# A change to a kernel

A Trainium2 kernel in raw Bass. Each change is traced through the code before it is run; then its result is given, and at the end why.

## The inputs

From the reference program:

~~~python
D_MODEL = 1024
BATCH = 1
SEQ = 2048
DEPTH = 2
DEC_BATCH = 8
DEC_SEQ = 16
PAST_LEN = 256
CHUNK = 64
N_A_LAYERS = DEPTH // 2
N_B_LAYERS = DEPTH - N_A_LAYERS
CONV_WIDTH = 3
D_CONV = D_MODEL
N_HEADS = 16
HEAD_DIM = 64
D_ATTN = N_HEADS * HEAD_DIM
Q_BLOCK = 128
EPS = 1e-6
kernel_name = "yoco_shortconv_stickbreaking_step"
_drawn_inputs = setup_inputs
def setup_inputs(seed: int = 0) -> dict:
    key = jax.random.key(seed)
    ks = jax.random.split(key, 20)
    f32 = jnp.float32
    nrm = lambda k, shape, s: jax.random.normal(k, shape, f32) * s
    return {
        "x_prompt": nrm(ks[0], (BATCH, SEQ, D_MODEL), 1.0),
        "x_sample": nrm(ks[1], (DEC_BATCH, DEC_SEQ, D_MODEL), 1.0),
        "state_conv": nrm(ks[2], (N_A_LAYERS, DEC_BATCH, CONV_WIDTH - 1, D_CONV), 1.0),
        "cache_k": nrm(ks[3], (DEC_BATCH, PAST_LEN, N_HEADS, HEAD_DIM), 1.0),
        "cache_v": nrm(ks[4], (DEC_BATCH, PAST_LEN, N_HEADS, HEAD_DIM), 1.0),
        "a_norm_pre": 1.0 + nrm(ks[5], (N_A_LAYERS, D_MODEL), 0.02),
        "a_w_in": nrm(ks[6], (N_A_LAYERS, D_MODEL, 4 * D_CONV), D_MODEL ** -0.5),
        "a_conv_w": nrm(ks[7], (N_A_LAYERS, CONV_WIDTH, D_CONV), CONV_WIDTH ** -0.5),
        "a_w_out": nrm(ks[8], (N_A_LAYERS, D_CONV, D_MODEL), D_CONV ** -0.5),
        "a_norm_post": 1.0 + nrm(ks[9], (N_A_LAYERS, D_MODEL), 0.02),
        "kv_norm": 1.0 + nrm(ks[10], (D_MODEL,), 0.02),
        "w_k": nrm(ks[11], (D_MODEL, D_ATTN), D_MODEL ** -0.5),
        "w_v": nrm(ks[12], (D_MODEL, D_ATTN), D_MODEL ** -0.5),
        "b_norm_pre": 1.0 + nrm(ks[13], (N_B_LAYERS, D_MODEL), 0.02),
        "b_w_in": nrm(ks[14], (N_B_LAYERS, D_MODEL, 2 * D_ATTN), D_MODEL ** -0.5),
        "b_w_out": nrm(ks[15], (N_B_LAYERS, D_ATTN, D_MODEL), D_ATTN ** -0.5),
        "b_norm_post": 1.0 + nrm(ks[16], (N_B_LAYERS, D_MODEL), 0.02),
    }
def setup_inputs(seed=0):
    import zlib
    import numpy as np
    out = dict(_drawn_inputs(seed))
    spreads = {}
    factors = {'a_norm_post': 3.278, 'kv_norm': 2.886, 'b_norm_pre': 4.149, 'b_norm_post': 4.945}
    for name, (base, spread) in spreads.items():
        noise = np.random.default_rng([zlib.crc32(name.encode()), seed]).standard_normal(out[name].shape)
        drawn = base * np.exp(spread * noise) if base else spread * noise
        out[name] = __import__('jax').numpy.asarray(drawn.astype(out[name].dtype))
    for name, factor in factors.items():
        out[name] = (out[name] * factor).astype(out[name].dtype)
    return out
~~~

## The kernel

This version passes the check below. Parts that the changes do not touch are left out, as marked.

~~~python
import concourse.bass as bass
from concourse import mybir
from contextlib import ExitStack
import itertools
import numpy as np
F32 = mybir.dt.float32
F32R = mybir.dt.float32r
ALU = mybir.AluOpType
ACT = mybir.ActivationFunctionType
P = 128
D = 1024
KT = D // P
SEQ = 2048
NB, NQ = 8, 16
T = SEQ + NB * NQ
NT = T // P
PAST = 256
H, HD = 16, 64
SCALE = HD ** -0.5
EPS = 1e-6
CW = 3
GROUPS = [(0, 512), (512, 512), (1024, 384), (1408, 384), (1792, 384)]
NG = len(GROUPS)
QT = SEQ // P
QG = 4
NGQ = QT // QG
MASKED = -1e30
def nothing(*_):
    pass
def token_tiles(eng, first, second, third=nothing, slots=2):
    def step(j, k):
        at = lambda k: (j + k // slots, k % slots)
# ... lines 33 to 50 left out
def apart(eng, passed):
    eng.sem_inc(passed, 1)
# ... lines 53 to 55 left out
def make_tools(nc, ctx):
    def sb(name, shape, dt=F32):
        return ctx.enter_context(nc.sbuf_tensor(name, shape, dt))
    def pb(name, shape):
        return ctx.enter_context(nc.psum_tensor(name, shape, F32))
    sems = []
    def sem(name):
        sems.append(nc.alloc_semaphore(name))
        return sems[-1]
    def give_back():
        nc.clear_and_free_semaphores(sems)
        nc.all_engine_barrier()
    ctx.callback(give_back)
# ... lines 69 to 75 stand in the diff
        x_in = sb("n_x", [P, S, D])
        xs = sb("n_xs", [P, S, D])
        junk = sb("n_junk", [P, D])
        ss = sb("n_ss", [P, S])
# ... lines 80 to 85 left out
        eps_set, ident_loaded, consts_loaded = sem("n_eps_set"), sem("n_ident_loaded"), sem("n_consts_loaded")
        raw_loaded, gain_loaded, next_loaded = sem2("n_raw_loaded"), sem("n_gain_loaded"), sem("n_next_loaded")
        hi_ready, scaled, split = sem("n_w_hi"), sem("n_w_scaled"), sem("n_w_split")
        projected, passed, warm = sem("n_projected"), sem("n_passed"), sem("n_warm")
        HK = KT // 2
        raw, _, _, (gain, _) = room
        block = ctx.enter_context(nc.Block())
        @block.sync
        def _(sp):
            def load(j, s):
                sp.wait_ge(xs_ready[s], j)
                if is_sample(j, s, S):
                    src = x_sample
                else:
                    src = x_prompt[bass.ds((S * j + s) * P, P), :]
                sp.dma_start(x_in[:, s, :], src).then_inc(x_loaded[s], 16)
            for t in range(S):
                load(0, t)
                if t == 0:
                    sp.dma_start(ident[:, :], ident_in).then_inc(ident_loaded, 16)
            for m in range(2):
                sp.dma_start(raw[:, m, :, :], order[m][0](0)).then_inc(raw_loaded[m], 16)
# ... lines 108 to 111 left out
            for dst, src in consts:
                sp.dma_start(dst, src, allow_slow_non_contiguous=True).then_inc(consts_loaded, 16)
            sp.wait_ge(consts_loaded, 16 * len(consts))
        @block.gpsimd
        def _(pool):
            load_gains(pool, [gain], [gain_in], gain_loaded)
            pool.wait_ge(gain_loaded, 16)
            for s in range(2):
# ... lines 120 to 123 left out
                pool.dma_start(raw[:, s, :, :], order[2 + s][0](0)).then_inc(next_loaded, 16)
            pool.wait_ge(next_loaded, 32)
        @block.scalar
        def _(act):
            act.wait_ge(eps_set, 1)
            act.activation(std[:, 0:1], epsb[:, :], ACT.Sqrt).then_inc(warm, 1)
            act.wait_ge(warm, 1)
            def sums(j, s):
# ... lines 132 to 136 left out
                act.activation(std[:, s:s + 1], ss[:, s:s + 1], ACT.Sqrt, scale=1.0 / D,
                               bias=epsb[:, :]).then_inc(std_ready[s], 1)
            def high(j, s):
                t = S * j + s
                for h in range(2):
                    act.wait_ge(turned[h], t + 1 + S * h)
                    act.activation(xh[:, h * HK:(h + 1) * HK, bass.ds(t * P, P)], ps[:, h, :, :],
                                   ACT.Copy).then_inc(hi_done[h], 1)
            token_tiles(act, sums, high, slots=S)
        @block.vector
        def _(dve):
            dve.memset(epsb[:, :], EPS).then_inc(eps_set, 1)
            def scale(j, s):
# ... lines 150 to 153 left out
                dve.tensor_scalar(xs[:, s, :], x_in[:, s, :], rstd[:, s:s + 1], None,
                                  ALU.mult).then_inc(xs_ready[s], 1)
            def low(j, s):
                t = S * j + s
                at = bass.ds(t * P, P)
                for h in range(2):
                    half = slice(h * HK, (h + 1) * HK)
                    dve.wait_ge(hi_done[h], t + 1)
# ... lines 162 to 170 stand in the diff
            pe.wait_ge(ident_loaded, 16)
            def project_group(g, kt0, kt1):
                a, n = GROUPS[g]
                if kt0 == 0:
# ... lines 175 to 177 left out
                mm = project(pe, pg[g][:, 0:n], room[1][0], room[2][0], xh, xl, a, n, kt0, kt1)
                if kt1 == KT:
                    mm.then_inc(projected, 1)
            for t in range(NT):
                j, s = divmod(t, S)
                pe.wait_ge(xs_ready[s], j + 1)
                for h in range(2):
                    wait_past(pe, lo_done[h], t)
                    for i in range(HK):
                        kt = h * HK + i
                        mm = pe.transpose(ps[:, h, i, :], xs[:, s, kt * P:(kt + 1) * P], ident[:, :])
                    mm.then_inc(turned[h], 1)
# ... lines 190 to 195 left out
def stream_room(nc, ctx, tag, n_gains):
    new = lambda name, shape, dt=F32: ctx.enter_context(nc.sbuf_tensor(tag + name, shape, dt))
# ... lines 198 to 205 left out
    for tile, src in zip(gains, sources):
# ... lines 207 to 255 left out
def project(pe, out, w_h, w_l, x_h, x_l, a, n, kt0=0, kt1=KT):
    for kt in range(kt0, kt1):
# ... lines 258 to 260 left out
        mm = pe.matmul(out, w_l[:, kt, :], x_h[:, kt, r], start=False, stop=(kt == KT - 1))
    return mm
def phase_conv(nc, order, room, pg, st_rows, cw_all, ident, xh, xl, y_t, y_stored, e_stored, conv_p, conv_s):
    with ExitStack() as ctx:
        sb, pb, sem, sem2 = make_tools(nc, ctx)
# ... lines 266 to 278 left out
        passed = sem("c_passed")
# ... lines 280 to 301 left out
        def _(pe):
            for c in range(KT):
                mm = pe.transpose(pm[:, 0, c * 16:(c + 1) * 16], st_rows[:, c * P:(c + 1) * P],
# ... lines 305 to 307 left out
            def projections(c, first_m):
                for m in range(first_m, 4):
                    s = m % 2
                    pe.wait_ge(w_ready[s], 2 * c + m // 2 + 1)
                    for g, (a, n) in enumerate(GROUPS):
                        pe.wait_ge(evac[(m - 1) % 4], NG * c + g + 1)
                        mm = project(pe, pg[g][:, 0:n], wh[s], wl[s], xh, xl, a, n)
# ... lines 315 to 319 left out
            for c in range(KT):
                mm = pe.transpose(pm[0:18, c // 4, (c % 4) * P:(c % 4 + 1) * P], edge[:, c, :], ident[:, :])
# ... lines 322 to 389 left out
def out_weights(nc, ctx, tag):
    wh = ctx.enter_context(nc.sbuf_tensor(tag + "wh", [P, KT, D], F32R))
    at = (nc.sbuf_base + 31) // 32 * 32
# ... lines 393 to 399 left out
X_PARTS = [(0, 2 * i, 2 * i + 2) for i in range(FIRST_PARTS)] + [(1, 0, KT // 2), (1, KT // 2, KT)]
X_PARTS += [(g, 0, KT) for g in range(2, NG)]
def split_high(act, x32, xh, x_hi, first, end):
    for g, k0, k1 in X_PARTS[first:end]:
        a, n = GROUPS[g]
        act.activation(xh[:, k0:k1, a:a + n], x32[:, k0:k1, a:a + n], ACT.Copy).then_inc(x_hi, 1)
def split_low(dve, x32, xh, xl, x_hi, x_lo, first, end):
    for i in range(first, end):
        g, k0, k1 = X_PARTS[i]
# ... lines 409 to 412 left out
def phase_out(nc, tag, y_t, y_stored, e_stored, w_out, post_gain, x_prompt, x_sample, ident, epsb, out_prompt, out_sample,
              x32, xh, xl, x_hi, x_lo, stored, begin_next):
    with ExitStack() as ctx:
        sb, pb, sem, sem2 = make_tools(nc, ctx)
# ... lines 417 to 431 left out
        consts, passed = sem(tag + "consts"), sem(tag + "passed")
# ... lines 433 to 440 left out
        def _(sp):
            def load_y(j, s):
                sp.dma_start(y_in[:, s, :, :], y_view[:, :, bass.ds((2 * j + s) * P, P)]).then_inc(y_loaded[s], 16)
            def load(j, s):
# ... lines 445 to 448 left out
                src = x_sample if is_sample(j, s) else x_prompt[bass.ds((2 * j + s) * P, P), :]
# ... lines 450 to 461 left out
        def _(pool):
            def store(j, s):
                pool.wait_ge(summed[s], j + 1)
                apart(pool, passed)
                dst = out_sample if is_sample(j, s) else out_prompt[bass.ds((2 * j + s) * P, P), :]
# ... lines 467 to 471 left out
        def _(act):
# ... lines 473 to 493 left out
            def keep(j, s):
# ... lines 495 to 579 left out
VW = 512
NVH = D // VW
# ... lines 582 to 585 left out
        sb, pb, sem, sem2 = make_tools(nc, ctx)
        sb("v_x_room", [P, KT * T])
        room = whole_room(sb, "v_", room)
        raw, wh, wl, (gain_kv, gain_b) = room
        hi = sb("v_hi", [P, 2, 512], F32R)
        lo = sb("v_lo", [P, 512], F32R)
# ... lines 592 to 594 left out
        vh = at_top("v_vh", [P, KT, VW], F32R, 0)
        vl, v_raw = (at_top("v_" + n, [P, KT, VW], dt, KT * VW * 4) for n, dt in (("vl", F32R), ("v_raw", F32)))
        pg = [pb(f"v_pg{g}", [P, 512]) for g in range(NG)]
# ... lines 598 to 600 left out
        passed, passed_sp = sem("v_passed"), sem("v_passed_sp")
# ... lines 602 to 605 left out
        v_loaded, v_hi, v_ready = sem2("v_v_loaded", KT), sem("v_v_hi"), sem("v_v_ready")
# ... lines 607 to 609 left out
        NV = NVH * NT
# ... lines 611 to 839 left out
Z_W = 512
ORDER = list(reversed(range(NGQ)))
UNITS = [(g, kp) for g in ORDER for kp in reversed(range(g + 1))]
# ... lines 843 to 846 left out
LEAD = 3800
PE_AT, ACT_AT, DVE_AT, POOL_AT, SP_AT = 0, 0, 600, 900, 1000
ZS, TS, US, KS, PS, AS, LAG = 2, 3, 4, 4, 8, 4, 2
# ... lines 850 to 854 left out
TOP_SIZE, EARLY_SIZE = 16 * SEQ, 8 * SEQ + 4 * (SEQ - FIRST_Q)
# ... lines 856 to 873 left out
PIECE_AT = run_up(piece_width(n) for n in range(N_PIECE))
# ... lines 875 to 903 left out
    for at, gx, m, part in chunks(pr):
# ... lines 905 to 916 left out
        self.top = top
        self.q, self.kh, self.kl = (at_top("a_" + n, [P, SEQ], F32R, at)
                                    for n, at in (("q0", Q_AT), ("kh0", KH_AT), ("kl0", KL_AT)))
# ... lines 920 to 924 left out
        for dst, top, bottom in self.sources:
# ... lines 926 to 937 left out
        _, top, bottom = self.sources[0]
        for part, src in ((slice(0, HD), top), (slice(HD, P), bottom)):
            sp.dma_start(self.q[part, 0:FIRST_Q].bitcast(F32), src[0:HD, 0:FIRST_Q]).then_inc(loaded, 16)
def phase_attend(nc, x_d, qz_v, w_room, qh_t, ql_t, kh_t, kl_t, sz_t, v_prompt, ident, oa_t, ob_t,
                 late, at_top, early, o_stored, ahead):
    with ExitStack() as ctx:
        sb, pb, sem, sem2 = make_tools(nc, ctx)
# ... lines 945 to 952 left out
        v_in = sb("a_v_in", [P, 2, QT, HD])
        a = sb("a_a", [P, US, QG, Z_W])
        keep = sb("a_keep", [P, KS, Z_W + 1])
        prod = sb("a_prod", [P, PS, Z_W + 2])
        ath = sb("a_ath", [P, AS, QG * P], F32R)
        atl = sb("a_atl", [P, AS, QG * P], F32R)
# ... lines 959 to 965 left out
        restart = pb("a_restart", [P, Z_W])
        assert nc.sbuf_base <= early.top - (TOP_SIZE - EARLY_SIZE)
        passed, passed_sp, q_rest = sem("a_passed"), sem("a_passed_sp"), sem("a_q_rest")
        qk_loaded, v_loaded = sem2("a_qk_loaded"), sem2("a_v_loaded")
        v_hi, v_ready = sem2("a_v_hi"), sem2("a_v_ready")
        z_ready, z_used, scanned, weighted = (sem("a_" + n) for n in ("z_ready", "z_used", "scanned", "weighted"))
        t_ready, at_hi, at_split, av_done = (sem("a_" + n) for n in ("t_ready", "at_hi", "at_split", "av_done"))
        ends_set, restart_set, o_read = sem("a_ends_set"), sem("a_restart_set"), sem("a_o_read")
# ... lines 974 to 1015 left out
        def _(sp):
# ... lines 1017 to 1021 left out
            def load_v(pr, hh):
                cols = bass.ds((2 * pr + hh) * HD, HD)
# ... lines 1024 to 1034 left out
            def do(what, pr, hh, n):
                last = is_pair(pr, NPAIR - 1)
                if what == "out":
# ... lines 1038 to 1040 left out
                    rows, at = bass.ds((2 * pr + hh) * HD, HD), slice(g * QG * P, (g + 1) * QG * P)
# ... lines 1042 to 1112 left out
        def _(pe):
# ... lines 1114 to 1131 left out
            def multiply(pr, hh, b):
                u, j = BLOCKS[b]
                c0, kb = block_from(b), QG * UNITS[u][1] + j
# ... lines 1135 to 1143 left out
            def value(pr, hh, b):
# ... lines 1145 to 1152 left out
                for q in range(block_from(b) // P, QG):
                    mm = pe.transpose(pt[:, turn_slot(hh, b), q * P:(q + 1) * P],
# ... lines 1155 to 1159 left out
            def chunk(pr, gx, m, part):
# ... lines 1161 to 1170 left out
                for k in range(PART_KT):
# ... lines 1172 to 1175 left out
                    mm = pe.matmul(pq[:, 0:n], wl[m][:, kt, :], x_h, start=False, stop=(kt == KT - 1))
# ... lines 1177 to 1191 left out
        def _(act):
            act.sem_inc(z_used, ZS)
            def score(pr, hh, n):
# ... lines 1195 to 1201 left out
                act.activation(keep[:, n % KS, 0:w], pz[:, n % ZS, 0:w], ACT.Sigmoid,
                               scale=-SCALE).then_inc(z_used, 1)
# ... lines 1204 to 1286 left out
        def _(pool):
# ... lines 1288 to 1296 left out
            def split_v(pr, hh):
                pool.wait_ge(v_loaded[hh], 16 * (pr + 1))
                apart(pool, passed)
                pool.tensor_copy(v2[hh][:, :, 0, :], v_in[:, hh, :, :]).then_inc(v_hi[hh], 1)
                pool.wait_ge(v_hi[hh], pr + 1)
                pool.tensor_tensor(v2[hh][:, :, 1, :], v_in[:, hh, :, :], v2[hh][:, :, 0, :].bitcast(F32),
                                   ALU.subtract).then_inc(v_ready[hh], 1)
# ... lines 1304 to 1335 left out
class Ahead:
# ... lines 1337 to 1350 left out
    def load_keys(self, sp, b):
        for kb in range(PAST // P):
            sp.dma_start(self.k_in[:, kb, :], self.cache_k[b, kb * P:(kb + 1) * P, :]).then_inc(self.k_loaded, 16)
    def load_sample(self, sp):
        self.load_keys(sp, 0)
        for dst, src in zip(self.new, self.new_from):
            sp.dma_start(dst[:, :, :], feature_major(src)[:, :, SEQ:T]).then_inc(self.new_loaded, 16)
    def load_y(self, sp, u, s):
        tok = bass.ds((QT - 1 - u) * P, P)
        for i, v in enumerate(self.y_from):
            sp.dma_start(self.y_in[:, s, i, :, :], feature_major(v)[:, :, tok]).then_inc(self.y_loaded[s], 16)
    def load_x(self, sp, u, s):
        sp.dma_start(self.x_io[:, s, :], self.x1[bass.ds((QT - 1 - u) * P, P), :]).then_inc(self.x_loaded[s], 16)
    def load_heads(self, sp, u, kts):
        tok = slice((QT - 1 - u) * P, (QT - u) * P)
        for i, v in enumerate(self.y_from[:2]):
            sp.dma_start(self.y_in[:, u, i, kts, :], feature_major(v)[:, kts, tok]).then_inc(self.y_loaded[u], 16)
    def load_tile(self, sp, u):
        tok = slice((QT - 1 - u) * P, (QT - u) * P)
        self.load_heads(sp, u, slice(0, KT - 1))
        sp.dma_start(self.y_in[:, u, 2, :, :], feature_major(self.y_from[2])[:, :, tok]).then_inc(self.y_loaded[u], 16)
# ... lines 1372 to 1378 stand in the diff
        NK, KB = PAST + NQ, PAST // P
        HP = KT // 2
# ... lines 1381 to 1386 stand in the diff
        y_loaded, x_loaded = ahead.y_loaded, ahead.x_loaded
        wh = sb("g_wh", [P, KT, D], F32R)
        gain = sb("g_gain", [P, D])
        yh, yl = ([at_weights(f"g_{n}{s}", [P, KT, P], F32R, (2 * i + s) * KT * P * 4) for s in range(2)]
                  for i, n in enumerate(("yh", "yl")))
# ... lines 1392 to 1406 stand in the diff
        w_hi, w_lo = sem("g_w_hi"), sem("g_w_lo")
        gain_loaded, passed, passed_sp = sem("g_gain_loaded"), sem("g_passed"), sem("g_passed_sp")
        y_sum, y_whole, y_hi, y_lo = sem2("g_y_sum"), sem2("g_y_whole"), sem2("g_y_hi"), sem2("g_y_lo")
        stored = sem2("g_stored")
        mm_done, squared, std_ready, rstd_ready = (sem("g_mm_done"), sem("g_squared"), sem("g_std_ready"),
                                                   sem("g_rstd_ready"))
        normed, summed = sem("g_normed"), sem("g_summed")
# ... lines 1414 to 1420 stand in the diff
        assert NB == KT and QT == 2 * NB
        def rounds(first, end):
            for r in range(first, end):
# ... lines 1424 to 1429 left out
            step(NB - 1)
        def is_step(j, *which):
            return isinstance(j, int) and j in which
# ... lines 1433 to 1441 stand in the diff
                    apart(sp, passed_sp)
                    ahead.load_y(sp, 2 * j + 3, 1)
                if not is_step(j, 0):
                    sp.wait_ge(stored[1], 16 * j)
# ... lines 1446 to 1453 stand in the diff
                if not is_step(j, NB - 1):
                    ahead.load_x(sp, 2 * j + 2, 0)
                else:
                    sp.dma_start(x_io[:, 0, :], ahead.x1[SEQ:T, :]).then_inc(x_loaded[0], 16)
                if not is_step(j, NB - 2, NB - 1):
                    sp.wait_ge(k_turned, NROUND * j + 2 * NROUND)
                    apart(sp, passed_sp)
                    ahead.load_keys(sp, j + 2)
                if not is_step(j, NB - 1):
                    sp.wait_ge(y_lo[0], j + 2)
                    apart(sp, passed_sp)
                    if is_step(j, NB - 2):
                        sp.dma_start(y_in[:, 0, 2, :, :], feature_major(ahead.y_from[2])[:, :, SEQ:T])\
                          .then_inc(y_loaded[0], 16)
                    else:
                        ahead.load_y(sp, 2 * j + 4, 0)
            load_v(0)
            sp.dma_start(gain[:, :], post_gain.partition_broadcast(P)).then_inc(gain_loaded, 16)
            sp.wait_ge(k_turned, NROUND)
            ahead.load_keys(sp, 1)
            for s in range(2):
                sp.wait_ge(o_stored[s], 32 * H * NGQ // 2)
            sp.wait_ge(y_lo[0], 1)
            ahead.load_y(sp, 2, 0)
            steps(sp, step)
        @block.gpsimd
        def _(pool):
            def pads(b):
                at_b = bass.ds(b * NQ, NQ)
                for top in range(2):
                    rows = slice(top * HD, (top + 1) * HD)
                    for pad, q in ((pad_h, qh), (pad_l, ql)):
                        pool.tensor_copy(pad[rows, :, :].rearrange("p f (i r) -> p f i r", r=PAD)
                                         [:, :, :, top * NQ:(top + 1) * NQ],
                                         q[rows, :, at_b].rearrange("p (f i) t -> p f i t", f=2)).then_inc(small, 1)
                    pool.wait_ge(small, 6 * b + 2 * (top + 1))
# ... lines 1490 to 1495 stand in the diff
                dst = out_sample if is_step(j, NB) else out_prompt[bass.ds((QT - 1 - s - 2 * j) * P, P), :]
                pool.dma_start(dst, x_io[:, s, :]).then_inc(stored[s], 16)
            def step(j):
                if not is_step(j, 0):
                    store(j - 1, 1)
                if not is_step(j, NB - 1):
                    pool.wait_ge(z_ready, 2 * j + 2)
                    apart(pool, passed)
# ... lines 1504 to 1516 stand in the diff
            pool.wait_ge(stored[0], 16 * (NB + 1))
            pool.wait_ge(stored[1], 16 * NB)
        @block.tensor
        def _(pe):
# ... lines 1521 to 1526 left out
            def half(j, s, n):
# ... lines 1528 to 1530 left out
                for kt in range(KT):
                    mm = products(s, n, kt)
                if n == 1:
                    mm.then_inc(mm_done, 1)
            def turn_keys(b, first, end):
# ... lines 1536 to 1542 stand in the diff
                    for i in range(4):
                        cols = slice((i0 + i) * P, (i0 + i + 1) * P)
                        mm = pe.transpose(pka[:, slot, i, :], k_in[:, kb, cols], ident[:, :])
                    mm.then_inc(k_turned, 1)
            def score(b):
                pe.wait_ge(small, 6 * (b + 1))
                pe.wait_ge(k_lo, NROUND * (b + 1))
                for f in range(2):
                    if not is_step(b, 0):
                        pe.wait_ge(picked, 2 * HP * (b - 1) + HP * (f + 1))
                    for i in range(HP):
                        hi, lo = (pad[:, f, i * P:(i + 1) * P] for pad in (pad_h, pad_l))
                        kh, kl = (kt[:, HP * f + i, :] for kt in (kth, ktl))
# ... lines 1556 to 1563 stand in the diff
                else:
# ... lines 1565 to 1581 stand in the diff
                    pe.wait_ge(picked, 2 * HP * b + HP * (f + 1))
                    pe.transpose(pka[:, f, 0, :], own[:, f, :], ident[:, :]).then_inc(o_turned, 1)
            def step(j):
                if is_step(j, 0):
                    for kt in range(KT):
                        pe.wait_ge(w_lo, kt + 1)
                        for s, n in ((0, 0), (0, 1), (1, 0)):
                            pe.wait_ge(y_lo[s], 1)
                            mm = products(s, n, kt)
                            if kt == KT - 1 and (s, n) == (0, 1):
                                mm.then_inc(mm_done, 1)
# ... lines 1593 to 1612 left out
                if not is_step(j, 0):
# ... lines 1614 to 1620 left out
        def _(act):
            def high_keys(b, first, end):
                for r, slot, kb, i0 in rounds(first, end):
                    act.wait_ge(k_turned, NROUND * b + r + 1)
                    act.activation(kth[:, i0:i0 + 4, kb * P:(kb + 1) * P], pka[:, slot, :, :],
                                   ACT.Copy).then_inc(k_hi, 1)
# ... lines 1627 to 1639 stand in the diff
                    for top in range(2):
                        rows = slice(top * HD, (top + 1) * HD)
                        mine = pka[rows, f, 0, :].rearrange("p (i g q) -> p i g q", g=2, q=NQ)[:, :, top, :]
                        act.activation(o_t[rows, HP * f:HP * (f + 1), bass.ds(b * NQ, NQ)], mine,
                                       ACT.Copy).then_inc(o_read, 1)
            def high(j, s):
                act.wait_ge(y_whole[s], j + 1)
                if not is_step(j, 0):
                    act.wait_ge(mm_done, 2 * j + s - 1)
                act.activation(yh[s][:, :, :], y_in[:, s, 0, :, :], ACT.Copy).then_inc(y_hi[s], 1)
            def rms(j, s):
                u = 2 * j + s
                act.wait_ge(mm_done, u + 1)
                if not is_step(j, 0) or s == 1:
# ... lines 1654 to 1656 left out
                act.activation(std[:, s:s + 1], ss[:, s:s + 1], ACT.Sqrt, scale=1.0 / D,
                               bias=epsb[:, :]).then_inc(std_ready, 1)
            def high_weights(first, end):
                for kt in range(first, end):
                    act.wait_ge(w_loaded[kt], 16)
                    act.activation(wh[:, kt, :], raw[:, kt, :], ACT.Copy).then_inc(w_hi, 1)
# ... lines 1663 to 1687 left out
        def _(dve):
            def low_keys(b, first, end):
                for r, slot, kb, i0 in rounds(first, end):
                    cols = slice(kb * P, (kb + 1) * P)
                    dve.wait_ge(k_hi, NROUND * b + r + 1)
                    dve.tensor_tensor(ktl[:, i0:i0 + 4, cols], pka[:, slot, :, :],
                                      kth[:, i0:i0 + 4, cols].bitcast(F32), ALU.subtract).then_inc(k_lo, 1)
# ... lines 1695 to 1704 stand in the diff
                    for i in range(HP):
                        rows = slice(2 * NQ * i, 2 * NQ * (i + 1))
                        dve.tensor_copy(own[rows, f, :], pzo[rows, f, i * P:(i + 1) * P]).then_inc(picked, 1)
            def whole(j, s):
                y = y_in[:, s, 0, :, :]
                dve.wait_ge(y_loaded[s], 48 * (j + 1) + 32)
                dve.tensor_tensor(y, y, y_in[:, s, 1, :, :], ALU.add).then_inc(y_sum[s], 1)
                dve.wait_ge(y_sum[s], j + 1)
                dve.tensor_tensor(y, y, y_in[:, s, 2, :, :], ALU.mult).then_inc(y_whole[s], 1)
            def whole_sample():
                dve.wait_ge(y_loaded[0], 48 * NB + 32 + 16)
                dve.wait_ge(o_read, 4 * NB)
                dve.tensor_tensor(y_in[:, 0, 0, :, :], o_t[:, :, :], y_in[:, 0, 2, :, :], ALU.mult)                   .then_inc(y_whole[0], 1)
            def low(j, s):
                dve.wait_ge(y_hi[s], j + 1)
                dve.tensor_tensor(yl[s][:, :, :], y_in[:, s, 0, :, :], yh[s][:, :, :].bitcast(F32),
                                  ALU.subtract).then_inc(y_lo[s], 1)
            def tail(j, s):
# ... lines 1723 to 1726 left out
                dve.scalar_tensor_tensor(xn[:, :], ph[:, s, :], rstd[:, s:s + 1], gain[:, :],
                                         ALU.mult, ALU.mult).then_inc(normed, 1)
                dve.wait_ge(normed, u + 1)
                dve.wait_ge(x_loaded[s], 16 * (j + 1))
                dve.tensor_tensor(x_io[:, s, :], xn[:, :], x_io[:, s, :], ALU.add).then_inc(summed, 1)
            def low_weights(first, end):
                for kt in range(first, end):
                    dve.wait_ge(w_hi, kt + 1)
                    dve.tensor_tensor(wl[:, kt, :], raw[:, kt, :],
                                      wh[:, kt, :].bitcast(F32), ALU.subtract).then_inc(w_lo, 1)
            def step(j):
# ... lines 1738 to 1743 stand in the diff
                if not is_step(j, NB - 1):
                    low_keys(j + 1, 2, NROUND)
                pick(j)
                if not is_step(j, NB - 1):
# ... lines 1748 to 1751 left out
            whole(0, 0)
            low_keys(0, 0, NROUND)
            whole(0, 1)
            low(0, 0)
# ... lines 1756 to 1761 stand in the diff
            steps(dve, step)
            whole_sample()
            low(NB, 0)
            tail(NB - 1, 1)
# ... lines 1766 to 1772 stand in the diff
    kp, vp, ks, vs = heads(k_prompt), heads(v_prompt), heads(k_sample), heads(v_sample)
    def scratch(name, shape):
        return nc.dram_tensor(name, shape, F32, kind="Internal").ap()
    y_t, qh_t, ql_t, kh_t, kl_t, sz_t, oa_t, ob_t = (
        scratch(n, [D, T]) for n in ("y_t", "qh_t", "ql_t", "kh_t", "kl_t", "sz_t", "oa_t", "ob_t"))
    x1 = scratch("x1", [T, D])
    x_d = scratch("x_d", [NGX, P, KT, 2, PW])
    with ExitStack() as ctx:
# ... lines 1781 to 1789 stand in the diff
        at_weights = lambda name, shape, dt, at: nc.alloc_sbuf_tensor_at(name, shape, dt, offset=w_at + at)
        at_top = lambda name, shape, dt, at: nc.alloc_sbuf_tensor_at(name, shape, dt,
                                                                     offset=top - (TOP_SIZE - EARLY_SIZE) + at)
        y_stored, e_stored = sem2("c_y_stored", NG), sem("c_e_stored")
        early = Early(sem, sem2, at_top, top, qh_t, ql_t, kh_t, kl_t)
        with ExitStack() as act_ctx:
            slab_at = (nc.sbuf_base + 31) // 32 * 32
            act_ctx.enter_context(nc.sbuf_tensor("slab", [P, KT * T], F32))
            at_slab = lambda name, dt: nc.alloc_sbuf_tensor_at(name, [P, KT, T], dt, offset=slab_at)
            with ExitStack() as conv_ctx:
                new = lambda name, shape, dt=F32: conv_ctx.enter_context(nc.sbuf_tensor(name, shape, dt))
                xh, st_rows, cw_all = new("a_xh", [P, KT, T], F32R), new("st_rows", [NB * 2, D]), new("cw_all", [P, KT, CW])
                xl = at_slab("a_xl", F32R)
                room = whole_room(new, "c_", w_room)
                order = conv_order(a_w_in[0], room)
# ... lines 1805 to 1812 stand in the diff
                           conv_s[0].rearrange("b w d -> (b w) d"))
            x32, xl = at_slab("b_x32", F32), at_slab("b_xl", F32R)
            xh = nc.alloc_sbuf_tensor_at("b_xh", [P, KT, T], F32R, offset=(nc.sbuf_base + 31) // 32 * 32)
            x_hi, x_lo, x1_stored = sem("b_x_hi"), sem("b_x_lo"), sem2("x1_stored")
# ... lines 1817 to 1820 left out
            phase_out(nc, "f_", y_t, y_stored, e_stored, a_w_out[0], a_norm_post[0], xp, xsm, ident, epsb, x1[0:SEQ, :],
                      x1[SEQ:T, :], x32, xh, xl, x_hi, x_lo, x1_stored, begin_next=lambda pool, sem: begin_stream(
                          pool, w_room, first, [kv_norm, b_norm_pre[0]], sem, "f_next_",
                          sem("f_next_split")))
            phase_keys(nc, k_v, w_v, qz_v, w_room, ident, x32, xh, xl, x_hi, x_lo, x1_stored, x_d, qh_t, ql_t, kh_t,
                       kl_t, kp, vp, ks, vs, early, at_top)
        late_at = (nc.sbuf_base + 31) // 32 * 32
        ctx.enter_context(nc.sbuf_tensor("late", [P, LATE_SIZE // 4], F32))
        late = lambda name, shape, dt, at: nc.alloc_sbuf_tensor_at(name, shape, dt, offset=late_at + at)
        o_stored = sem2("a_o_stored")
        ahead = Ahead(sem, sem2, late, at_top, qh_t, ql_t, kh_t, kl_t, cache_k.rearrange("b t h d -> b t (h d)"), oa_t,
# ... lines 1832 to 1838 stand in the diff
_OUTS = [(1, SEQ, D), (NB, NQ, D), (1, 1, 2, D), (1, NB, 2, D), (1, SEQ, H, HD), (1, SEQ, H, HD),
         (NB, NQ, H, HD), (NB, NQ, H, HD)]
def kernel(**inputs):
    import concourse.bacc as bacc
    from concourse.bass_utils import run_bass_kernel_spmd
# ... lines 1844 to 1850 stand in the diff
    build(nc, *args)
    r = run_bass_kernel_spmd(nc, [{"in_" + n: a for n, a in arrays.items()}], core_ids=[0])
    return tuple(r.results[0][f"out_{i}"] for i in range(len(_OUTS)))
~~~

## The check

Each version is built for the chip and then run in the instruction-level simulator with its race detector on. The run must end, and the outputs must be finite and agree with the reference within bounds. A version can fail by a data race, a semaphore race, a deadlock, NaN or inf, wrong values, a read of memory that it has not written, or a refusal by the build. The simulator fills memory that was never written with NaN and refuses most reads of bytes that still belong to an earlier tile. The race detector takes semaphore waits and drains, with what follows from them, as order. Queue order serves between TensorE's matmuls and transposes, except in the row-tile case below; on another engine it does not order a compute instruction's write after an earlier compute instruction's read, whatever the distance. It also counts as data races, when nothing orders them, two engines on one PSUM bank and 32-partition quadrant, reads included; two matmuls from different row tiles of one tiling mode into one bank and quadrant; and two Pool instructions in which different Q7 cores both read or both write the same 16 partitions, the cores being counted from each operand's start partition. A wait on an engine's compute instruction covers its earlier compute instructions. Most reads of SBUF or PSUM bytes last written under another tensor's name are refused, padding included.

## Change 1, to the kernel above

~~~diff
--- before.py
+++ after.py
@@ -69,7 +69,7 @@
     def sem2(name, n=2):
         return [sem(f"{name}{i}") for i in range(n)]
     return sb, pb, sem, sem2
-def phase_norm_in(nc, x_prompt, x_sample, ident, ident_in, epsb, xh, xl, consts, rounded, order, gain_in, room, pg):
+def phase_norm_in(nc, x_prompt, x_sample, ident, ident_in, epsb, xh, xl, consts, order, gain_in, room, pg):
     with ExitStack() as ctx:
         sb, pb, sem, sem2 = make_tools(nc, ctx)
         S = 4
@@ -162,9 +162,6 @@
                     dve.tensor_tensor(xl[:, half, at], ps[:, h, :, :], xh[:, half, at].bitcast(F32),
                                       ALU.subtract).then_inc(lo_done[h], 1)
             token_tiles(dve, scale, low, slots=S)
-            dve.wait_ge(consts_loaded, 16 * len(consts))
-            for dst, src in rounded:
-                dve.tensor_copy(dst[:, :], src[:, :])
         @block.tensor
         def _(pe):
             pe.sem_inc(turned[1], S)
@@ -1372,7 +1369,7 @@
         self.load_x(sp, u, u)
 def feature_major(ap):
     return ap.rearrange("(kt p) t -> p kt t", p=P)
-def phase_finish(nc, ahead, at_weights, top, cache_v, v_sample, ident, epsb, identr, mask_r, o_stored, post_gain,
+def phase_finish(nc, ahead, at_weights, top, cache_v, v_sample, ident, epsb, first_s, o_stored, post_gain,
                  out_prompt, out_sample):
     with ExitStack() as ctx:
         sb, pb, sem, sem2 = make_tools(nc, ctx)
@@ -1381,6 +1378,7 @@
         W = HP * P
         PAD = P + 2 * NQ
         NROUND = KB * KT // 4
+        KEYS_AT = [kb * P for kb in range(KB)] + [NK - P]
         raw, wl, k_in, y_in, x_io = ahead.raw, ahead.wl, ahead.k_in, ahead.y_in, ahead.x_io
         qh, ql, knh, knl = ahead.new
         w_loaded, k_loaded, new_loaded = ahead.w_loaded, ahead.k_loaded, ahead.new_loaded
@@ -1392,15 +1390,23 @@
         xn = sb("g_xn", [P, D])
         ss, std, rstd = (sb("g_" + n, [P, 2]) for n in ("ss", "std", "rstd"))
         pad_h, pad_l = (sb(f"s_{n}", [P, 2, HP * PAD], F32R) for n in ("pad_h", "pad_l"))
-        v_in = sb("s_v_in", [P, KB, D])
-        vn_in = sb("s_vn_in", [NQ, D])
+        NV = KB + 1
+        v_at = (nc.sbuf_base + 31) // 32 * 32
+        sb("s_v_room", [P, NV * D])
+        v_in, vl = (nc.alloc_sbuf_tensor_at("s_" + n, [P, NV, D], dt, offset=v_at)
+                    for n, dt in (("v_in", F32), ("vl", F32R)))
+        vh = sb("s_vh", [P, NV, D], F32R)
         kth, ktl = (sb(f"s_{n}", [P, KT, NK], F32R) for n in ("kth", "ktl"))
         a = sb("s_a", [P, 2, NK])
-        keep = sb("s_keep", [P, 2, NK])
-        prod = sb("s_prod", [P, 2, NK + 1])
-        at = [sb(f"s_at{f}", [P, KB + 1, P]) for f in range(2)]
+        at_at = (nc.sbuf_base + 31) // 32 * 32
+        sb("s_at_room", [P, 4 * NV * P])
+        shared = lambda name, shape, dt, at: nc.alloc_sbuf_tensor_at(name, shape, dt, offset=at_at + at)
+        keep, prod = (shared("s_" + n, [P, 2, NK], F32, i * 2 * NK * 4) for i, n in enumerate(("keep", "prod")))
+        ath, atl = ([shared(f"s_{n}{f}", [P, NV, P], F32R, (2 * i + f) * NV * P * 4) for f in range(2)]
+                    for i, n in enumerate(("ath", "atl")))
+        restart = sb("s_restart", [P, NK])
         own = sb("s_own", [P, 2, P])
-        o_t = sb("s_o_t", [P, KT, P])
+        o_t = qh
         ph = pb("g_ph", [P, 2, D])
         pzo = pb("s_pzo", [P, 2, W])
         pka = pb("s_pka", [P, 2, 4, P])
@@ -1414,7 +1420,8 @@
         v_loaded, cleared, small = sem("s_v_loaded"), sem("s_cleared"), sem("s_small")
         k_turned, k_hi, k_lo = sem("s_k_turned"), sem("s_k_hi"), sem("s_k_lo")
         z_ready, z_used, scanned, weighted = sem("s_z_ready"), sem("s_z_used"), sem("s_scanned"), sem("s_weighted")
-        a_turned, at_ready, av_done = sem("s_a_turned"), sem("s_at_ready"), sem("s_av_done")
+        v_open, v_hi, v_ready, restart_set = sem("s_v_open"), sem("s_v_hi"), sem("s_v_ready"), sem("s_restart_set")
+        a_turned, at_hi, at_ready, av_done = sem("s_a_turned"), sem("s_at_hi"), sem("s_at_ready"), sem("s_av_done")
         picked, o_turned, o_read = sem("s_picked"), sem("s_o_turned"), sem("s_o_read")
         assert nc.sbuf_base <= top - (TOP_SIZE - EARLY_SIZE)
         block = ctx.enter_context(nc.Block())
@@ -1433,9 +1440,11 @@
         @block.sync
         def _(sp):
             def load_v(b):
+                sp.wait_ge(v_open, b + 1)
+                apart(sp, passed_sp)
                 for kb in range(KB):
                     sp.dma_start(v_in[:, kb, :], cache_v[b, kb * P:(kb + 1) * P, :]).then_inc(v_loaded, 16)
-                sp.dma_start(vn_in[:, :], v_sample[bass.ds(b * NQ, NQ), :]).then_inc(v_loaded, 16)
+                sp.dma_start(v_in[P - NQ:P, KB, :], v_sample[bass.ds(b * NQ, NQ), :]).then_inc(v_loaded, 16)
             def step(j):
                 if not is_step(j, NB - 1):
                     sp.wait_ge(y_lo[1], j + 1)
@@ -1446,8 +1455,6 @@
                     apart(sp, passed_sp)
                     ahead.load_x(sp, 2 * j + 1, 1)
                 if not is_step(j, NB - 1):
-                    sp.wait_ge(av_done, 2 * j + 2)
-                    apart(sp, passed_sp)
                     load_v(j + 1)
                 sp.wait_ge(stored[0], 16 * j + 16)
                 apart(sp, passed_sp)
@@ -1490,6 +1497,13 @@
                     apart(pool, passed)
                 for dst, src in ((kth, knh), (ktl, knl)):
                     pool.tensor_copy(dst[:, :, PAST:NK], src[:, :, at_b]).then_inc(small, 1)
+            def split_v(b):
+                pool.wait_ge(v_loaded, 16 * NV * (b + 1))
+                apart(pool, passed)
+                pool.tensor_copy(vh[:, :, :], v_in[:, :, :]).then_inc(v_hi, 1)
+                pool.wait_ge(v_hi, b + 1)
+                pool.tensor_tensor(vl[:, :, :], v_in[:, :, :], vh[:, :, :].bitcast(F32),
+                                   ALU.subtract).then_inc(v_ready, 1)
             def store(j, s):
                 pool.wait_ge(summed, 2 * j + s + 1)
                 apart(pool, passed)
@@ -1504,13 +1518,26 @@
                     pool.wait_ge(small, 6 * j + 6)
                     apart(pool, passed)
                     pads(j + 1)
+                if not is_step(j, NB - 1):
+                    pool.wait_ge(av_done, 2 * j + 2)
+                    apart(pool, passed)
+                    pool.memset(v_in[:, KB, :], 0.0).then_inc(v_open, 1)
                 store(j, 0)
+                if not is_step(j, NB - 1):
+                    split_v(j + 1)
+            pool.memset(v_in[:, KB, :], 0.0).then_inc(v_open, 1)
             for pad in (pad_h, pad_l):
                 pool.memset(pad[:, :, :].bitcast(F32), 0.0).then_inc(cleared, 1)
-            pool.memset(prod[:, :, NK:NK + 1], 1.0).then_inc(cleared, 1)
+            pool.memset(a[:, :, NK - 1:NK], 0.0).then_inc(cleared, 1)
             pool.wait_ge(cleared, 3)
             pool.wait_ge(new_loaded, 64)
             pads(0)
+            for s in range(2):
+                pool.wait_ge(o_stored[s], 32 * H * NGQ // 2)
+            apart(pool, passed)
+            pool.memset(restart[:, 0:PAST], 0.0).then_inc(restart_set, 1)
+            pool.tensor_copy(restart[:, PAST:NK], first_s[:, :]).then_inc(restart_set, 1)
+            split_v(0)
             steps(pool, step)
             store(NB - 1, 1)
             store(NB, 0)
@@ -1536,7 +1563,7 @@
                 if first == 0:
                     pe.wait_ge(k_loaded, 16 * KB * (b + 1))
                     if not is_step(b, 0):
-                        pe.wait_ge(at_ready, 4 * b)
+                        pe.wait_ge(at_ready, 2 * b)
                 for r, slot, kb, i0 in rounds(first, end):
                     if r >= 2:
                         pe.wait_ge(k_lo, NROUND * b + r - 1)
@@ -1556,8 +1583,8 @@
                         o = pzo[:, f, 0:NK]
                         pe.matmul(o, hi, kh, start=(i == 0), stop=False)
                         pe.matmul(o, hi, kl, start=False, stop=False)
-                        pe.matmul(o, lo, kh, start=False, stop=False)
-                    pe.matmul(pzo[:, f, PAST:NK], identr[:, :], mask_r[:, :], start=False, stop=True)                        .then_inc(z_ready, 1)
+                        mm = pe.matmul(o, lo, kh, start=False, stop=(i == HP - 1))
+                    mm.then_inc(z_ready, 1)
             def turn_weights(b):
                 if not is_step(b, 0):
                     pe.wait_ge(o_read, 4 * b)
@@ -1565,17 +1592,20 @@
                     pe.wait_ge(k_lo, NROUND)
                 for f in range(2):
                     pe.wait_ge(weighted, 2 * b + f + 1)
-                    for kb in range(KB):
-                        pe.transpose(pka[:, f, kb, :], a[:, f, kb * P:(kb + 1) * P], ident[:, :])
-                    pe.transpose(pka[0:NQ, f, KB, :], a[:, f, PAST:NK], ident[:, :]).then_inc(a_turned, 1)
+                    for kb, k0 in enumerate(KEYS_AT):
+                        mm = pe.transpose(pka[:, f, kb, :], a[:, f, k0:k0 + P], ident[:, :])
+                    mm.then_inc(a_turned, 1)
             def weigh(b):
-                pe.wait_ge(v_loaded, 16 * (KB + 1) * (b + 1))
+                pe.wait_ge(v_ready, b + 1)
                 for f in range(2):
-                    pe.wait_ge(at_ready, 4 * b + 2 * (f + 1))
+                    pe.wait_ge(at_ready, 2 * b + f + 1)
                     cols = slice(f * W, (f + 1) * W)
-                    for kb in range(KB):
-                        pe.matmul(pzo[:, f, :], at[f][:, kb, :], v_in[:, kb, cols], start=(kb == 0), stop=False)
-                    pe.matmul(pzo[:, f, :], at[f][0:NQ, KB, :], vn_in[:, cols], start=False, stop=True)                        .then_inc(av_done, 1)
+                    o = pzo[:, f, :]
+                    for kb in range(NV):
+                        pe.matmul(o, ath[f][:, kb, :], vh[:, kb, cols], start=(kb == 0), stop=False)
+                        pe.matmul(o, ath[f][:, kb, :], vl[:, kb, cols], start=False, stop=False)
+                        mm = pe.matmul(o, atl[f][:, kb, :], vh[:, kb, cols], start=False, stop=(kb == NV - 1))
+                    mm.then_inc(av_done, 1)
             def turn_out(b):
                 pe.wait_ge(k_lo, NROUND * ((b + 2) if not is_step(b, NB - 1) else NB))
                 for f in range(2):
@@ -1627,13 +1657,13 @@
             def squash(b):
                 for f in range(2):
                     act.wait_ge(z_ready, 2 * b + f + 1)
-                    act.activation(a[:, f, :], pzo[:, f, 0:NK], ACT.Sigmoid, scale=SCALE)
+                    act.activation(a[:, f, 0:NK - 1], pzo[:, f, 0:NK - 1], ACT.Sigmoid, scale=SCALE)
                     act.activation(keep[:, f, :], pzo[:, f, 0:NK], ACT.Sigmoid, scale=-SCALE).then_inc(z_used, 1)
             def weights(b):
+                act.wait_ge(weighted, 2 * b + 2)
                 for f in range(2):
                     act.wait_ge(a_turned, 2 * b + f + 1)
-                    act.activation(at[f][:, 0:KB, :], pka[:, f, 0:KB, :], ACT.Copy).then_inc(at_ready, 1)
-                    act.activation(at[f][0:NQ, KB, :], pka[0:NQ, f, KB, :], ACT.Copy).then_inc(at_ready, 1)
+                    act.activation(ath[f][:, :, :], pka[:, f, 0:NV, :], ACT.Copy).then_inc(at_hi, 1)
             def out(b):
                 for f in range(2):
                     act.wait_ge(o_turned, 2 * b + f + 1)
@@ -1695,10 +1725,16 @@
             def scan(b):
                 for f in range(2):
                     dve.wait_ge(z_used, 2 * b + f + 1)
-                    dve.tensor_tensor_scan(prod[:, f, 0:NK][:, ::-1], keep[:, f, :][:, ::-1],
-                                           keep[:, f, :][:, ::-1], 1.0, ALU.mult, ALU.bypass).then_inc(scanned, 1)
+                    dve.tensor_tensor_scan(prod[:, f, :][:, ::-1], keep[:, f, :][:, ::-1],
+                                           restart[:, ::-1], 0.0, ALU.mult, ALU.add).then_inc(scanned, 1)
                     dve.wait_ge(scanned, 2 * b + f + 1)
-                    dve.tensor_tensor(a[:, f, :], a[:, f, :], prod[:, f, 1:NK + 1], ALU.mult).then_inc(weighted, 1)
+                    dve.tensor_tensor(a[:, f, 0:NK - 1], a[:, f, 0:NK - 1], prod[:, f, 1:NK],
+                                      ALU.mult).then_inc(weighted, 1)
+            def low_weighted(b):
+                for f in range(2):
+                    dve.wait_ge(at_hi, 2 * b + f + 1)
+                    dve.tensor_tensor(atl[f][:, :, :], pka[:, f, 0:NV, :], ath[f][:, :, :].bitcast(F32),
+                                      ALU.subtract).then_inc(at_ready, 1)
             def pick(b):
                 for f in range(2):
                     dve.wait_ge(av_done, 2 * b + f + 1)
@@ -1738,6 +1774,7 @@
                 if not is_step(j, 0):
                     tail(j - 1, 1)
                     low(j, 1)
+                low_weighted(j)
                 if not is_step(j, NB - 1):
                     low_keys(j + 1, 0, 2)
                 tail(j, 0)
@@ -1756,6 +1793,7 @@
             low(0, 1)
             low_weights(0, KT // 2)
             dve.wait_ge(cleared, 3)
+            dve.wait_ge(restart_set, 2)
             scan(0)
             low_weights(KT // 2, KT)
             dve.wait_ge(gain_loaded, 16)
@@ -1766,7 +1804,7 @@
             tail(NB, 0)
 def build(nc, x_prompt, x_sample, state_conv, cache_k, cache_v, a_norm_pre, a_w_in, a_conv_w, a_w_out,
           a_norm_post, kv_norm, w_k, w_v, b_norm_pre, b_w_in, b_w_out, b_norm_post, ident_in,
-          mask_s_in, y_prompt, y_sample, conv_p, conv_s, k_prompt, v_prompt, k_sample, v_sample):
+          first_s_in, y_prompt, y_sample, conv_p, conv_s, k_prompt, v_prompt, k_sample, v_sample):
     flat = lambda ap: ap.rearrange("b t d -> (b t) d")
     heads = lambda ap: ap.rearrange("b t h d -> (b t) (h d)")
     xp, xsm, yp, ysm = flat(x_prompt), flat(x_sample), flat(y_prompt), flat(y_sample)
@@ -1781,9 +1819,7 @@
         sb, pb, sem, sem2 = make_tools(nc, ctx)
         ident = sb("ident", [P, P])
         epsb = sb("eps", [P, 1])
-        mask_s = sb("mask_s", [P, NQ])
-        identr = sb("identr", [P, P], F32R)
-        mask_sr = sb("mask_sr", [P, NQ], F32R)
+        first_s = sb("first_s", [P, NQ])
         w_at = (nc.sbuf_base + 31) // 32 * 32
         w_room = stream_room(nc, ctx, "w_", 2)
         top = (nc.sbuf_top - EARLY_SIZE) // 32 * 32
@@ -1805,8 +1841,8 @@
                 consts = [(st_rows[:, :], state_conv[0].rearrange("b w d -> (b w) d"))]
                 consts += [(cw_all[:, :, w], a_conv_w[0, w].rearrange("(c p) -> p c", p=P)) for w in range(CW)]
                 pg = [conv_ctx.enter_context(nc.psum_tensor(f"c_pg{g}", [P, 512], F32)) for g in range(NG)]
-                consts += [(mask_s[:, :], mask_s_in)]
-                phase_norm_in(nc, xp, xsm, ident, ident_in, epsb, xh, xl, consts, [(identr, ident), (mask_sr, mask_s)],
+                consts += [(first_s[:, :], first_s_in)]
+                phase_norm_in(nc, xp, xsm, ident, ident_in, epsb, xh, xl, consts,
                               order, a_norm_pre[0], room, pg)
                 phase_conv(nc, order, room, pg, st_rows, cw_all, ident, xh, xl, y_t, y_stored, e_stored,
                            conv_p[0, 0],
@@ -1832,7 +1868,7 @@
                       ob_t, sz_t, b_w_out[0], x1)
         phase_attend(nc, x_d, qz_v, w_room, qh_t, ql_t, kh_t, kl_t, sz_t, vp, ident, oa_t, ob_t,
                      late, at_top, early, o_stored, ahead)
-        phase_finish(nc, ahead, at_weights, top, cache_v.rearrange("b t h d -> b t (h d)"), vs, ident, epsb, identr, mask_sr,
+        phase_finish(nc, ahead, at_weights, top, cache_v.rearrange("b t h d -> b t (h d)"), vs, ident, epsb, first_s,
                      o_stored, b_norm_post[0], yp, ysm)
 _INS = ["x_prompt", "x_sample", "state_conv", "cache_k", "cache_v", "a_norm_pre", "a_w_in", "a_conv_w",
         "a_w_out", "a_norm_post", "kv_norm", "w_k", "w_v", "b_norm_pre", "b_w_in", "b_w_out", "b_norm_post"]
@@ -1844,7 +1880,7 @@
     nc = bacc.Bacc("TRN2", target_bir_lowering=False, num_devices=1)
     arrays = {name: np.ascontiguousarray(inputs[name]) for name in _INS}
     arrays["ident"] = np.eye(P, dtype=np.float32)
-    arrays["mask_s"] = np.where(np.arange(NQ)[None, :] >= np.arange(P)[:, None] % NQ, MASKED, 0.0)\
+    arrays["first_s"] = np.where(np.arange(NQ)[None, :] == np.arange(P)[:, None] % NQ, 1.0, 0.0)\
         .astype(np.float32)
     args = [nc.dram_tensor("in_" + n, a.shape, F32, kind="ExternalInput").ap() for n, a in arrays.items()]
     args += [nc.dram_tensor(f"out_{i}", s, F32, kind="ExternalOutput").ap() for i, s in enumerate(_OUTS)]
~~~

### Trace

1. Hunks in order.
- `phase_norm_in` loses `rounded` and the DVE wait and copies.
- `phase_finish` gets `first_s` for `identr`, `mask_r`.
- New `KEYS_AT` = [0, 128, 144], since NK = 272.
- SBUF: `v_in`/`vl` share one room, `vh` is new, `keep`/`prod` share a room with `ath`/`atl`, `restart` is new, `o_t = qh`.
- Semaphores `v_open`, `v_hi`, `v_ready`, `restart_set`, `at_hi` are new.
- SP: `load_v` waits on `v_open`, and new V rows go to partitions 112..127 of slot KB.
- Pool: `split_v`, memsets of `v_in[:, KB]`, `a[:, :, 271]` and `restart`.
- PE: `at_ready` wait becomes 2*b, the mask matmul goes, three full transposes, 9 matmuls per f.
- ACT: `a` written to 0:271, `ath` written.
- DVE: additive scan, `low_weighted`.
- `build`: `first_s` replaces the mask.

2. Norm phase. Who orders the constants once DVE's wait is gone? SP still runs `sp.wait_ge(consts_loaded, 16 * len(consts))`. The only printed reader of `first_s` is Pool, two phases later. The names `identr` and `mask_sr` leave every printed call with their definitions. Closed.

3. Scan mathematics. The state is `keep[i]*prod[i+1] + restart[i]`, reversed, from 0. For query q, `restart` is 1 only at column 256+q. Columns above give 0, column 256+q gives 1, and below it comes the product of keeps.
- q=0: `a[255]*prod[256]` = a[255]*1, the correct last key. `a[256]*prod[257]` = 0.
- q=7: `a[262]*prod[263]` = a[262], and a[263] meets 0.
- q=15: `prod[271]` = 1 and `a[270]` is kept. `a[271]` would need weight 0, and the memset gives it.

The partition order of a row is (i, g, q), so query = p % 16, which `first_s` uses.

4. Transposes and V. Block 2 covers keys 144..271, and its first 112 rows repeat cached keys. Do they count twice? `v_in[0:112, KB]` is zero by memset. Rows 112..127 hold keys 256..271, exactly `P - NQ:P`. Every row of block 2 is finite. `pka[:, f, 0:3]` is 1536 bytes of a 2 KiB bank.

5. `v_in`/`vl` aliasing. First trip: the Pool memset gives v_open = 1; SP waits for 1 and issues three DMAs, v_loaded = 48; `split_v(0)` waits 16*3*1 = 48. `vh` is copied, v_hi = 1, then `vl = v_in - vh` runs over exactly the same elements, after the wait. PE reads `vl` under its own name. Batch j+1: Pool waits av_done 2j+2 and memsets, v_open = j+2; SP waits b+1 = j+2. Slots 0 and 1 are rewritten by DMA and slot KB by memset plus DMA, so all of `v_in` is last written as `v_in`. At j=6, v_open reaches 8 and `load_v(7)` waits 8. At j=7 nothing is opened or split. The removed SP wait on av_done follows from `v_open`.

6. `keep`/`prod` against `ath`/`atl`. Room bytes: keep 0..2175, prod 2176..4351, ath 0..3071, atl 3072..6143. Can `ath[0]` be written while DVE still reads prod for f=1? `act.wait_ge(weighted, 2 * b + 2)` closes that. Can `keep` of b+1 overwrite `ath[1]` while PE reads it? `score(b+1)` waits on `picked` of b, which needs `av_done`, so both halves of `weigh(b)` are ahead of it on PE. The Trainium skill (TensorE page) says matmuls complete in program order, so z_ready covers them. DVE's prod write follows z_used. Each tensor is fully rewritten before its read.

7. PSUM. `pka` f is read by ACT, then by DVE after at_hi 2b+f+1. While DVE reads bank 0, ACT reads bank 1. The next writer is `turn_keys(b+1)`, which waits at_ready 2(b+1): two per batch, both from DVE. `weigh` waits 2b+f+1. For b=0 these are 1 and 2; for b=7 they are 15 and 16. `pzo` is rewritten only after the chain z_used, weighted, a_turned, at_ready. The score group starts at i==0 and now ends at i==3; the start on kb==0 of `weigh` is one per bank. Sound.

8. `o_t = qh`. Is `qh` F32? `load_sample` sends it by SP DMA without `bitcast`, whereas the F32R tile `self.q` needs one; the Trainium skill (DMA page) says a float32r destination casts, on GpSimd only. So it is F32, and no rounding enters. Its width is T-SEQ = 128, like the old tile. ACT writes the 16 columns of batch b after `pads(b)` has read them (small, score, ..., o_turned). `pads(b+1)` reads other columns. DVE reads the whole after o_read 32. Whether `qh` shares bytes with something late is decided in lines left out.

9. `a[:, :, 271]`. The memset comes before cleared = 3. DVE waits for 3, and PE's first read follows `weighted`. ACT and DVE now write only 0:271, so the zero survives all eight batches. `restart` is read after `restart_set` 2.

10. Deadlock. Pool step j waits z_ready 2j+2, av_done 2j+2, then summed 2j+1, then v_loaded of j+1. av_done needs `low_weighted(j)`, which follows `tail(j-1, 1)` and `low(j, 1)`. Those need mm_done 2j and x_loaded[1] = 16j, given from j = 2 on by SP step j-1 before its `load_v`, and at j = 1 by `load_tile` earlier. SP step j reaches `load_v(j+1)` without needing `store(j, 0)`, which comes later on both sides. `weigh(j)` needs v_ready j+1 from Pool step j-1, whose waits include summed 2j-1 and the load. No cycle in the printed lines. PE must issue the half giving mm_done 2j before `weigh(j)`; that order is left out.

11. In-flight stores of the attention outputs. `vh`, `restart`, `prod`, and through them `ath`/`atl`, follow `o_stored`. `a[271]`, `kth`/`ktl` and `keep(0)` do not. From the common base: pads end at 51296, v room 63584, vh 75872, keys 93280, `a` 95456, so `keep` is 95456..97631. Attention's printed tensors reach about 82 KB without its left-out ones (`a_v1`, `a_wh1` and `a_wl1` add 16 KB), which puts anything declared after `atl` beyond about 98400. The exact position is not shown, so no overlap is established.

12. Space. The phase grows by 7992 bytes, less 576 for the dropped constants. The total cannot be formed, as LATE_SIZE and the weight room are left out.

13. Operands. Pool touches SBUF only, always from partition 0 in the new instructions. The scan's two inputs both start at partition 0. The new DVE subtract takes one PSUM input. The new F32R matmul inputs are all written as F32R. All are legal.

14. Forecast. No fault follows from the printed lines. The riskiest new access is the ACT write of `ath` over `keep`/`prod`, closed by `act.wait_ge(weighted, 2 * b + 2)`. What remains is the unseen placement of the in-flight store sources, the space total and PE's order. A pass is expected.

Verdict before the run: it passes the check (chance of passing: 77 in 100).

### Result

The version passed the check. It also gave the right result on a Trainium2 chip.

## Why change 1 passed

A near version failed with a data race:

~~~text
RaceCondition: Single-core race (core 0)
WRITE(s_ath0_27170) without proper synchronization with prior op READ(s_keep_27168) which is DVE instruction #1920, but this WRITE is only synchronized with DVE instructions through #1919.
[cut]
~~~

From that version to this one:

~~~diff
--- before.py
+++ after.py
@@ -1521,4 +1521,5 @@
                 if not is_step(j, NB - 1):
                     pool.wait_ge(av_done, 2 * j + 2)
+                    apart(pool, passed)
                     pool.memset(v_in[:, KB, :], 0.0).then_inc(v_open, 1)
                 store(j, 0)
@@ -1660,4 +1661,5 @@
                     act.activation(keep[:, f, :], pzo[:, f, 0:NK], ACT.Sigmoid, scale=-SCALE).then_inc(z_used, 1)
             def weights(b):
+                act.wait_ge(weighted, 2 * b + 2)
                 for f in range(2):
                     act.wait_ge(a_turned, 2 * b + f + 1)
~~~

`ath` and `keep` have separate names but share one room: `keep` covers bytes 0..2175 and `ath[0]` covers 0..1535, so `keep[:, 1, :]` (1088..2175) lies partly under `ath[0]`. DVE's `scan(b)` runs scan f=0, multiply f=0, scan f=1, multiply f=1. ACT's `act.wait_ge(a_turned, 2 * b + f + 1)` for f=0 reaches back, through PE's `pe.wait_ge(weighted, 2 * b + f + 1)`, only to the multiply of f=0. DVE may then still be reading `keep[:, 1, :]`.

The line `act.wait_ge(weighted, 2 * b + 2)` keeps it right: the second multiply follows the second scan, so no read of `keep` or `prod` remains. The near version lacked it. The message reports the write of `s_ath0` synchronized with DVE only through #1919, while #1920 reads `s_keep`. Likely #1919 is the multiply of f=0 and #1920 the scan of f=1; the message prints no opcode.

The deciding rule, from the message and the check's terms, is that a wait covers an engine's instructions only up to the one waited on. The reverse overlap, `keep` of b+1 over `ath` of b, holds because `z_ready` comes from PE matmuls issued after `weigh(b)`, and the Trainium skill's TensorE page has matmuls complete in program order.

The trace in hindsight. Step 6 decided it: it laid out the shared room in bytes, asked whether `ath[0]` can be written while DVE is still busy with f=1, and closed that with the line the near version lacked. Its question is false in naming `prod`: by the step's own bytes `prod` starts at 2176, beyond the end of `ath[0]` at 1535, so the read at risk is that of `keep` for f=1, as the message says. The same wait closes it. Step 2 is false in "two phases later": `phase_finish` is five phases after `phase_norm_in`, with `phase_conv`, `phase_out`, `phase_keys` and `phase_attend` between. The constant is still loaded long before. Steps 8, 10, 11 and 12 left doubts on unseen lines: the placement of `qh`, PE's order in `step`, the in-flight stores and the space total. The pass shows that the build found room and the checker met no race or deadlock there; the chip run gave the right result.

To carry over. When a change gives two groups of tiles the same bytes under different names, compare the byte ranges per half and check that the first write of the new group waits for the last read of every overlapped half, not only the half with the same index.
